# A change to a kernel

A Trainium2 kernel in Tile. Each change is traced through the code before it is run; then its result is given, and at the end why.

## The inputs

From the reference program:

~~~python
D_MODEL = 2048
BATCH = 1
SEQ = 256
DEPTH = 2
HEAD_DIM = 128
ROT_DIM = HEAD_DIM // 4
ROPE_THETA = 500000.0
NORM_EPS = 1e-6
D_FF = 4 * D_MODEL
D_PLE = 256
N_A_LAYERS = DEPTH // 2
N_B_LAYERS = DEPTH - N_A_LAYERS
QBLOCK = 128
NEG_INF = -1e30
FORCE_SCORE = 1e9
TINY = 1e-20
DILATED_GROUPS = ((128, 1), (512, 4), (2048, 16))
HEADS_PER_GROUP_A = D_MODEL // (2 * HEAD_DIM)
NSA_HEADS = D_MODEL // HEAD_DIM
NSA_KV_GROUPS = 4
CMP_LEN = 32
CMP_STRIDE = 16
CMP_HIDDEN = 2 * HEAD_DIM
SLC_LEN = 64
SLC_TOP_N = 16
WIN_LEN = 512
N_NSA_BRANCH = 3
kernel_name = "yoco_dilated_nsa_hybrid"
_drawn_inputs = setup_inputs
def setup_inputs(seed: int = 0) -> dict:
    key = jax.random.key(seed)
    ks = jax.random.split(key, 24)
    f32 = jnp.float32
    def nrm(k, shape, fan_in, scale=1.0):
        return jax.random.normal(k, shape, f32) * (scale * fan_in ** -0.5)
    def gain(k, shape):
        return 1.0 + 0.02 * jax.random.normal(k, shape, f32)
    GA = len(DILATED_GROUPS)
    a_in_cols = 3 * GA * HEADS_PER_GROUP_A * HEAD_DIM
    a_out_rows = HEADS_PER_GROUP_A * HEAD_DIM
    b_q_cols = NSA_HEADS * HEAD_DIM + N_NSA_BRANCH * NSA_HEADS
    kv_cols = 6 * NSA_KV_GROUPS * HEAD_DIM
    return {
        "x": jax.random.normal(ks[0], (BATCH, SEQ, D_MODEL), f32),
        "p": jax.random.normal(ks[1], (DEPTH, BATCH, SEQ, D_PLE), f32),
        "a_w_in": nrm(ks[2], (N_A_LAYERS, D_MODEL, a_in_cols), D_MODEL),
        "a_w_out": nrm(ks[3], (N_A_LAYERS, a_out_rows, D_MODEL), a_out_rows),
        "b_w_qg": nrm(ks[4], (N_B_LAYERS, D_MODEL, b_q_cols), D_MODEL),
        "b_w_out": nrm(ks[5], (N_B_LAYERS, NSA_HEADS * HEAD_DIM, D_MODEL), NSA_HEADS * HEAD_DIM),
        "kv_norm_g": gain(ks[6], (D_MODEL,)),
        "w_kv_shared": nrm(ks[7], (D_MODEL, kv_cols), D_MODEL),
        "cmp_pe_k": 0.1 * jax.random.normal(ks[8], (CMP_LEN, HEAD_DIM), f32),
        "cmp_w1_k": nrm(ks[9], (CMP_LEN * HEAD_DIM, CMP_HIDDEN), CMP_LEN * HEAD_DIM),
        "cmp_w2_k": nrm(ks[10], (CMP_HIDDEN, HEAD_DIM), CMP_HIDDEN, 2.0),
        "cmp_pe_v": 0.1 * jax.random.normal(ks[11], (CMP_LEN, HEAD_DIM), f32),
        "cmp_w1_v": nrm(ks[12], (CMP_LEN * HEAD_DIM, CMP_HIDDEN), CMP_LEN * HEAD_DIM),
        "cmp_w2_v": nrm(ks[13], (CMP_HIDDEN, HEAD_DIM), CMP_HIDDEN, 2.0),
        "attn_norm_g": gain(ks[14], (DEPTH, D_MODEL)),
        "mlp_norm_g": gain(ks[15], (DEPTH, D_MODEL)),
        "mlp_w1": nrm(ks[16], (DEPTH, D_MODEL, D_FF), D_MODEL),
        "mlp_w2": nrm(ks[17], (DEPTH, D_FF, D_MODEL), D_FF, 0.5),
        "ple_norm_g": gain(ks[18], (DEPTH, D_MODEL)),
        "ple_w_gate": nrm(ks[19], (DEPTH, D_MODEL, D_MODEL), D_MODEL),
        "ple_w_proj": nrm(ks[20], (DEPTH, D_PLE, D_MODEL), D_PLE, 0.5),
        "final_norm_g": gain(ks[21], (D_MODEL,)),
    }
def setup_inputs(seed=0):
    import zlib
    import numpy as np
    out = dict(_drawn_inputs(seed))
    spreads = {}
    factors = {'kv_norm_g': 6.148,
     'cmp_pe_k': 4.098,
     'attn_norm_g': 6.448,
     'mlp_norm_g': 3.634,
     'ple_norm_g': 64.0,
     'final_norm_g': 7.596,
     'cmp_pe_v': 8.0}
    for name, (base, spread) in spreads.items():
        noise = np.random.default_rng([zlib.crc32(name.encode()), seed]).standard_normal(out[name].shape)
        drawn = base * np.exp(spread * noise) if base else spread * noise
        out[name] = __import__('jax').numpy.asarray(drawn.astype(out[name].dtype))
    for name, factor in factors.items():
        out[name] = (out[name] * factor).astype(out[name].dtype)
    return out
~~~

## The kernel

This version passes the check below. Parts that the changes do not touch are left out, as marked.

~~~python
import math
from contextlib import ExitStack
import numpy as np
import concourse.bass as bass
import concourse.tile as tile
from concourse import mybir
from concourse._compat import with_exitstack
F32 = mybir.dt.float32
F32R = mybir.dt.float32r
AF = mybir.ActivationFunctionType
ALU = mybir.AluOpType
P = 128
D = 2048
T = 256
KT = D // P
DH = 128
EPS = 1e-6
SCALE = DH ** -0.5
NEG = -1e30
TINY = 1e-20
HA = 8
NGA = 3
HB = 16
GB = 4
# ... lines 25 to 31 stand in the diff
H_BUFS = 20
SPLIT_AHEAD = 3
RAW_BUFS, HI_BUFS, LO_BUFS = 4, 6, 5
G_ATTN, G_MLP, G_PLE, G_KV, G_FIN = 0, 2, 4, 6, 7
def f32(ap):
    return ap.bitcast(F32)
def residues(ap):
    return ap.rearrange("p (n r) -> p r n", r=4)
def lined(ap):
    return ap.rearrange("p (r n) -> p r n", r=4)
class Program:
    def __init__(self):
        self.steps, self.active, self.waiting, self.after = [], [], [], []
    def op(self, fn):
        self.steps.append((None, fn))
    def chunk(self, src, fn, kind="w"):
        self.steps.append(((src, kind), fn))
    def collect(self, fn):
        kept, self.steps = self.steps, []
        fn()
        got, self.steps = self.steps, kept
        return got
    def advance(self):
        started, self.waiting = self.waiting, []
        going = []
        for g in self.active + started:
            try:
                (self.after if next(g) == "tensor" else going).append(g)
            except StopIteration:
                pass
        self.active = going
    def finish_tensor(self):
        after, self.after = self.after, []
        for g in after:
            self.begin(g)
    def until(self, cond):
        for _ in range(100):
            if cond():
                return
            self.advance()
            self.finish_tensor()
        raise RuntimeError("a step waits for what no earlier step makes")
    def begin(self, g):
        try:
            next(g)
            self.active.append(g)
        except StopIteration:
            pass
    def run(self, load, copy, sub):
        units = [u for u, _ in self.steps if u is not None]
        raw, hi, lo = {}, {}, {}
        loaded = at = copied = subbed = 0
        held = {"w": 0, "A": 0}
        for unit, fn in self.steps:
            if unit is None:
                g = fn()
                if g is not None:
# ... lines 89 to 95 stand in the diff
            while loaded < len(units) and loaded <= far:
                src, kind = units[loaded][0], units[loaded][1].replace("F", "w")
                if kind in held:
                    if held[kind] >= {"w": RAW_BUFS, "A": R7_BUFS}[kind]:
                        break
                    held[kind] += 1
                raw[loaded] = load(loaded, src, kind)
                loaded += 1
            def subtract():
                nonlocal subbed
                kind = units[subbed][1]
                lo[subbed] = sub(subbed, raw.pop(subbed), hi[subbed], kind)
                if kind in "wBF":
                    held[{"B": "A", "F": "w"}.get(kind, kind)] -= 1
                subbed += 1
            while copied < loaded and copied <= at + ahead + (ahead > 0):
                kind = units[copied][1]
                if kind in "BC":
                    before = max(n for n in range(copied) if units[n][1] == "DB"["BC".index(kind)])
                    while subbed <= before:
                        subtract()
                hi[copied] = copy(copied, raw[copied], kind)
                copied += 1
            while subbed < copied and subbed <= at + ahead:
                subtract()
            if not starting:
                self.advance()
            self.waiting += fn(hi.pop(at), lo.pop(at)) or []
            self.finish_tensor()
            at += 1
        self.until(lambda: not self.active and not self.waiting)
@with_exitstack
def kernel_body(ctx: ExitStack, tc: tile.TileContext, a: dict, out: bass.AP):
    nc = tc.nc
    ctx.enter_context(tc.manual_schedule())
    prog = Program()
    const = ctx.enter_context(tc.tile_pool(name="const", bufs=1))
    xpool = ctx.enter_context(tc.tile_pool(name="x", bufs=1))
    stat = ctx.enter_context(tc.tile_pool(name="stat", bufs=2))
    tmp = ctx.enter_context(tc.tile_pool(name="tmp", bufs=2))
    xap = ctx.enter_context(tc.tile_pool(name="xa", bufs=KT))
    wpool = ctx.enter_context(tc.tile_pool(name="w", bufs=4))
    pspool = ctx.enter_context(tc.tile_pool(name="ps", bufs=1, space=bass.MemoryType.PSUM))
    cur = {}
    twos = [4]
    def mm(*args, **kw):
        twos[0] = 4
        nc.tensor.matmul(*args, **kw)
    def flip(*args):
        twos[0] = 4
        nc.tensor.transpose(*args)
    def three_twos():
        twos[0] = 3
    def one_two():
        twos[0] = 1
    def open_pool(key):
        es = ExitStack()
        cur[key] = es.enter_context(tc.tile_pool(name=key, reuse_waits="tile", bufs=1))
        cur[key + "/es"] = es
    def close_pool(key):
        cur.pop(key)
        cur.pop(key + "/es").close()
    def bank():
        return pspool.tile([P, 512], F32, tag="mm", name="mm", bufs=4)
    def banks2():
        return pspool.tile([P, 2, 512], F32, tag="at", name="at", bufs=2)
    gains = const.tile([P, 8, KT], F32, name="gains")
    xp = [xpool.tile([P, 2 * T], F32, name=f"x{j}") for j in range(KT // 2)]
    x = [xp[k // 2][:, k % 2 * T:(k % 2 + 1) * T] for k in range(KT)]
# ... lines 165 to 171 stand in the diff
    pair = const.tile([P, 64], F32, name="pair")
    warm = const.tile([P, 1], F32, name="warm")
    nc.scalar.copy(warm, ones[:, :1])
    def load_x(j):
        nc.sync.dma_start(xp[j], a["xT"][:, j * 2 * T:(j + 1) * 2 * T])
    seven = {}
    def load(n, src, kind):
        if kind == "A":
            t = cur["h"].tile([P, 2 * CH], F32, tag="r7", name="r7", bufs=R7_BUFS)
            for i in range(2):
                nc.sync.dma_start(t[:, i * CH:(i + 1) * CH], src[i])
            seven["load"] = t
            return t
# ... lines 185 to 192 stand in the diff
    def pieces(n):
        return [slice(0, CH // 2), slice(CH // 2, CH)] if n == 0 else [slice(0, CH)]
    def part_of(t, kind):
        if kind == "A":
            return t[:, 512:1536]
        if kind == "D":
            return t[:, 1536:]
        return seven["T"]
    def slabs():
        return [next(seven["slabs"]) for _ in range(2)]
    def copy(n, t, kind):
        if kind == "F":
            hi = slabs()
            for i in range(2):
                nc.scalar.copy(hi[i], t[:, i * 512:(i + 1) * 512])
            return hi
        hi = wpool.tile([P, CH], F32R, tag="hi", name="whi", bufs=HI_BUFS)
        if kind != "w":
            src = part_of(t, kind)
# ... lines 212 to 218 stand in the diff
        return hi
    def sub(n, t, hi, kind):
        if kind == "F":
            lo = slabs()
            for i in range(2):
                nc.vector.tensor_sub(lo[i], t[:, i * 512:(i + 1) * 512], f32(hi[i]))
            return lo
        lo = wpool.tile([P, CH], F32R, tag="lo", name="wlo", bufs=LO_BUFS)
        if kind != "w":
            src = part_of(t, kind)
            w = src.shape[1]
            nc.vector.tensor_sub(lo[:, :w], src, f32(hi)[:, :w])
            if kind == "D":
                s = seven["T"] = cur["h"].tile([P, CH], F32, tag="T", name="T", bufs=1)
                b11_22 = t.rearrange("p (a b c) -> p a b c", a=2, b=2)[:, :, 1, :]
                nc.vector.tensor_add(s.rearrange("p (a c) -> p a c", a=2), b11_22,
                                     t[:, None, :512].to_broadcast([P, 2, 512]))
            if kind == "B":
                s = seven["T"]
                nc.vector.tensor_add(s[:, :512], s[:, :512], t[:, 1536:])
# ... lines 239 to 244 stand in the diff
        def __init__(self):
            self.acc, self.n, self.done, self.r = None, 0, 0, None
        def square(self, k, eng=None):
            s = stat.tile([P, T], F32, tag="acc", name="acc") if self.n == 0 else \
                tmp.tile([P, T], F32, tag="sq", name="sq", bufs=3)
            if self.n == 0:
                self.acc = s
            if eng is None:
                nc.scalar.activation(s, x[k], AF.Square)
            else:
                eng.tensor_mul(s, x[k], x[k])
            self.n += 1
            return s
        def add(self, s, eng=None):
            if s is not self.acc:
                (eng or nc.vector).tensor_add(self.acc, self.acc, s)
            self.done += 1
        def column(self, parts):
            ps = banks2()[:, 0, :] if parity[0] else bank()
            for j in range(2):
                for i, p in enumerate(parts):
                    mm(ps[:, j:j + 1], p[:, j * P:(j + 1) * P], ones[:, :1],
                                     start=i == 0, stop=i == len(parts) - 1)
            three_twos()
            return ps
        def root(self, ps):
            self.v, self.z = (stat.tile([P, 2], F32, tag=n, name=n) for n in ("sv", "sz"))
            nc.vector.tensor_scalar(self.v, ps[:, :2], 1.0 / D, EPS, op0=ALU.mult, op1=ALU.add)
            nc.scalar.activation(self.z, self.v, AF.Sqrt)
        def invert(self):
            v, z = self.v, self.z
            y, r = (stat.tile([P, 2], F32, tag=n, name=n) for n in ("sy", "col"))
            nc.vector.reciprocal(y, z)
            nc.vector.tensor_mul(z, y, y)
# ... lines 279 to 287 left out
        def factor(self, roped=False):
            while self.done < KT:
                yield
            yield "tensor"
            ps = self.column([self.acc])
            yield
            self.root(ps)
            yield
            self.invert()
            yield "tensor"
            rp = self.spread(ps)
            yield
            r = stat.tile([P, T], F32, tag="sr", name="sr", bufs=1)
            nc.scalar.copy(r, rp)
            if roped:
                yield
                self.rc = stat.tile([P, T], F32, tag="rc", name="rc", bufs=1)
                self.rs = stat.tile([32, T], F32, tag="rs", name="rs", bufs=1)
                inner, table = (lined, residues) if roped == "residues" else (lined, lined)
                nc.vector.tensor_mul(inner(self.rs), inner(r[:32, :]), table(ropeS))
                nc.vector.tensor_copy(self.rc, r)
                nc.vector.tensor_mul(inner(self.rc[:32, :]), inner(r[:32, :]), table(ropeC))
            self.r = r
        @property
        def rb(self):
            return self.r
    def split_hi(k, gi):
        t = xap.tile([P, 2 * T], F32R, tag="xa", name="xa")
        nc.scalar.activation(t[:, :T], x[k], AF.Identity, scale=gains[:, gi, k:k + 1])
        return t
    def split_lo(t, k, gi):
        nc.vector.scalar_tensor_tensor(t[:, T:], x[k], gains[:, gi, k:k + 1], f32(t[:, :T]),
                                       op0=ALU.mult, op1=ALU.subtract)
    def split_residues(k, gi, to):
        t = xap.tile([P, 2 * T], F32R, tag="xa", name="xa")
# ... lines 323 to 328 stand in the diff
    def split_x(k, gi, to):
        t = split_hi(k, gi)
        yield
        split_lo(t, k, gi)
        to[k] = t
    def renorm(k, gi, to, norm):
        t = split_hi(k, gi)
        s = norm.square(k)
        yield
        split_lo(t, k, gi)
        to[k] = t
        norm.add(s)
    def have(acts, k):
        prog.until(lambda: acts[k] is not None)
        return acts[k]
    def mm_tiles(hi, lo, tiles):
        n = 0
        while n < len(tiles):
            by = 2 if n < 2 * twos[0] else 1
            for ps, col, rhs, first, _ in tiles[n:n + by]:
                nc.tensor.matmul(ps, hi[:, col:col + P], rhs, start=first, stop=False)
            for ps, col, rhs, _, last in tiles[n:n + by]:
                nc.tensor.matmul(ps[:, :T], lo[:, col:col + P], rhs[:, :T], start=False, stop=last)
            n += by
        twos[0] = 0
    def three(ps, hi, lo, col, rhs, first, last):
        mm(ps, hi[:, col:col + P], rhs[:, :T], start=first, stop=False)
        mm(ps, hi[:, col:col + P], rhs[:, T:], start=False, stop=False)
        mm(ps, lo[:, col:col + P], rhs[:, :T], start=False, stop=last)
    def sum_halves(ps):
        s = tmp.tile([P, T], F32, tag="es", name="es", bufs=4)
        nc.scalar.copy(s, ps[:, :T])
        t = tmp.tile([P, T], F32, tag="et", name="et", bufs=7)
        nc.vector.tensor_add(t, ps[:, T:], s)
        return t
    parity = [0]
    def four_banks():
# ... lines 366 to 368 left out
        return [p[:, i, :] for p in (banks2(), banks2()) for i in range(2)]
    def delayed(g, n):
        for _ in range(n):
            yield
        yield from g
    def quad(src, nk, acts, done, hooks=None, single_ring=False, late=False):
        st = []
        for c in range(nk // 2):
# ... lines 377 to 389 left out
            for fn in (hooks or {}).get(c, ()):
                prog.op(fn)
    def single(src, acts, done, mid=(), ring=bank, one_half=False):
        st = []
        for c in range(2):
            def step(hi, lo, c=c):
# ... lines 396 to 400 left out
                if one_half:
                    for ps, col, rhs, first, end in tiles:
                        three(ps[:, :T], hi, lo, col, rhs, first, end)
# ... lines 404 to 410 left out
    def token_major(src, acts, done, hooks=None, ring=bank):
        st = []
        for c in range(KT // 2):
            def step(hi, lo, c=c):
                if c == 0:
                    if ring is bank:
                        st.extend([bank(), bank()])
                    else:
                        b = banks2()
# ... lines 420 to 431 left out
            for fn in (hooks or {}).get(c, ()):
                prog.op(fn)
    def to_head(ps, norm, dst, roped, mark, late=0):
# ... lines 435 to 447 left out
            nc.vector.tensor_mul(sh, sh, norm.rs)
            nc.vector.tensor_add(dst[:32, :], dst[:32, :], sh)
        mark()
    def split_to(dst, src):
        nc.scalar.copy(dst[:, :T], src)
        yield
        nc.vector.tensor_sub(dst[:, T:], src, f32(dst[:, :T]))
    def add_to_x(k, ps):
        nc.vector.tensor_add(x[k], ps[:, :T], x[k])
        nc.vector.tensor_add(x[k], ps[:, T:], x[k])
    def new_x():
        return [None] * KT
    def out_proj(src, nk, oT, gi, to, norm, hooks, single_ring):
        for q in range(4):
            def done(f, ps, q=q):
                add_to_x(4 * q + f, ps)
                yield
                yield from renorm(4 * q + f, gi, to, norm)
            quad(lambda c, q=q: src[q * (nk // 2) + c], nk, oT, done, hooks if q == 0 else None,
                 single_ring and q == 0, "twos" if nk == HA else True)
            if q == 0 and single_ring:
                prog.op(lambda: parity.__setitem__(0, 1))
        if nk == HA:
            prog.op(one_two)
    def mlp(layer, xg, norm, to, norm2, pg):
        h = [None] * (4 * KT)
        kept, forms, acc = {}, {}, []
        def halves(ps):
            s = cur["h"].tile([P, 2 * T], F32, tag="ew", name="ew", bufs=3)
            nc.scalar.copy(s, ps)
            return s
        opened = [0]
        def mono():
            opened[0] += 1
# ... lines 482 to 488 stand in the diff
                t = tmp.tile([P, T], F32, tag="et", name="et", bufs=7)
                nc.vector.tensor_add(t, s[:, :T], s[:, T:])
            else:
                t = sum_halves(ps)
            yield
            while norm.r is None:
                yield
            nc.vector.scalar_tensor_tensor(t, t, 0.0, norm.rb, op0=ALU.max, op1=ALU.mult)
            yield
            nc.scalar.activation(t, t, AF.Square)
            ht = cur["h"].tile([P, 2 * T], F32R, tag="h", name="h", bufs=H_BUFS)
            yield from split_to(ht, t)
            h[k] = ht
            kept[k] = t
            if k % 2 == 0:
                return
            yield
            one, two = kept.pop(k - 1), kept.pop(k)
            a11, a21, a12, a22 = one[:, :P], one[:, P:], two[:, :P], two[:, P:]
            s = cur["h"].tile([P, 2 * T], F32, tag="ew", name="ew", bufs=3)
            d1, s2, s3, s4 = (s[:, i * P:(i + 1) * P] for i in range(4))
            nc.vector.tensor_sub(d1, a21, a22)
            nc.vector.tensor_sub(s3, a11, a21)
            nc.vector.tensor_sub(s2, d1, a11)
            nc.vector.tensor_add(s4, a12, s2)
            yield
            sh = cur["h"].tile([P, 2 * T], F32R, tag="fh", name="fh", bufs=5)
            nc.scalar.copy(sh, s)
            yield
            sl = cur["h"].tile([P, 2 * T], F32R, tag="fl", name="fl", bufs=5)
            nc.vector.tensor_sub(sl, s, f32(sh))
            forms[k // 2] = sh, sl
        def seven_products(j, which):
            def put(i, act, hi, lo, col):
                ah, al = act
                wh, wl = hi[:, col:col + 512], lo[:, col:col + 512]
                ps = acc[(2, 3, 4, 5, 6, 1, 7)[i]]
# ... lines 526 to 534 left out
            def step(hi, lo):
                if which == "A":
                    if j == 0:
                        acc.extend(bank() for _ in range(4))
# ... lines 539 to 542 left out
                elif which == "B":
# ... lines 544 to 553 left out
        def finish():
            p3, p5, p7, p6, p1, p2, p4 = acc[1:]
# ... lines 556 to 572 left out
            for n in range(2):
                flat.append(banks2().rearrange("p a b -> p (a b)"))
# ... lines 575 to 580 left out
            for n in range(2):
                for i in range(2):
                    y = xp[4 + 2 * n + i]
# ... lines 584 to 593 left out
        def down_done(b, k, ps):
            s = halves(ps)
            nc.vector.tensor_add(x[k], s[:, :T], x[k])
            nc.vector.tensor_add(x[k], s[:, T:], x[k])
            if b == NFB - 1:
                yield
                yield from renorm(k, G_PLE + layer, to, norm2)
        def up(k):
            base = layer * 128 + 8 + 2 * (k - 4)
            single(lambda c: a["w1"][base + c], xg, lambda ps: up_done(k, ps), ring=mono)
        def down(b, f):
            base = layer * 64 + 2 * (b * 8 + f)
            single(lambda c: a["w2d"][base + c], Shifted(h, b * KT), lambda ps: down_done(b, f, ps),
                   ring=mono)
        quad(lambda c: a["w1"][layer * 128 + c], KT, xg, lambda f, ps: up_done(f, ps, False),
             {4: [norm.factor]}, late=True)
        order = [("u", k) for k in range(4, KT)]
        for b in range(NFB):
            nxt = [("u", k) for k in range((b + 1) * KT, (b + 2) * KT)] if b < NFB - 1 else []
            d = [("d", b, f) for f in range(8)]
            order += d[:4] + nxt[:4] + d[4:] + nxt[4:]
        parts = [(j, n) for j in range(32) for n in (("AD", "B", "C") if j else ("A", "DB", "C"))]
        made = {("u", k): -3 for k in range(4)}
        made.update((what, n) for n, what in enumerate(order))
        first, last = 2, len(order) - 2
        ready = [3 * sum(made["u", 2 * j + 1] <= n - 3 for j in range(32)) for n in range(last + 1)]
        done = 0
        for n, what in enumerate(order):
            if n == len(order) - 7:
                prog.op(lambda: load_p(layer, pg))
            if what[0] == "u":
                up(what[1])
            else:
                down(*what[1:])
# ... lines 628 to 634 stand in the diff
                for p in which:
                    seven_products(j, p)
                done += 1
        assert done == len(parts)
        prog.op(lambda: parity.__setitem__(0, 0))
    def last_features(layer, pg, xg, norm, norm2, gates):
        xt, kept, st, e = [], [], {}, {}
        feature = slice(D - 512, D)
        one = lambda n: stat.tile([P, 2], F32, tag=n, name=n)
        def products(ps, acts, k, j, wh, wl, first, last):
            t = have(acts, k)
            th, tl = t[:, j * P:(j + 1) * P], t[:, T + j * P:T + (j + 1) * P]
            for lhs, w in ((th, wh), (tl, wh), (th, wl)):
                mm(ps, lhs, w, start=first and lhs is th and w is wh, stop=last and w is wl)
        def projection(hi, lo):
            ps = [bank(), bank()]
            for k in range(2):
                cols = slice(k * 512, (k + 1) * 512)
                for j in range(2):
                    products(ps[j], pg, k, j, hi[:, cols], lo[:, cols], k == 0, k == 1)
            e["p"] = cur["h"].tile([P, CH], F32, tag="T", name="T", bufs=1)
            for j in range(2):
                nc.scalar.copy(e["p"][:, j * 512:(j + 1) * 512], ps[j])
            for j in range(2):
                flat = bank()
                for f in range(4):
                    flip(flat[:, f * P:(f + 1) * P], x[12 + f][:, j * P:(j + 1) * P], ident)
                xt.append(cur["h"].tile([P, 2 * T], F32, tag="ew", name="ew", bufs=3))
                nc.vector.tensor_copy(xt[j], flat)
            e["g"] = cur["h"].tile([P, 2 * T], F32, tag="ew", name="ew", bufs=3)
            nc.gpsimd.dma_start(e["g"], a["gF"])
        def pieces():
            for n in range(12):
                yield cur["h"].tile([P, 2 * T], F32R, tag="h", name="h", bufs=H_BUFS)
            for n in range(5):
                yield cur["h"].tile([P, 2 * T], F32R, tag="fh", name="fh", bufs=5)
                yield cur["h"].tile([P, 2 * T], F32R, tag="fl", name="fl", bufs=5)
            r7 = cur["h"].tile([P, 2 * CH], F32R, tag="r7", name="r7", bufs=R7_BUFS)
            for n in range(4):
                yield r7[:, n * 512:(n + 1) * 512]
        seven["slabs"] = pieces()
# ... lines 676 to 700 left out
        def early():
# ... lines 702 to 707 left out
            for j in range(2):
                mm(ps[:, j:j + 1], norm2.acc[:, j * P:(j + 1) * P], ones[:, :1], start=True, stop=True)
# ... lines 710 to 727 left out
            for n in range(6):
                if n % 2 == 0:
                    yield
                y = xp[n].rearrange("p (k t) -> p k t", k=2)[:, :, :P]
# ... lines 732 to 734 left out
        def rest():
# ... lines 736 to 742 left out
            flat = banks2()
            flat = [flat[:, 0, :], flat[:, 1, :], banks2()[:, 0, :]]
# ... lines 745 to 766 left out
        def second_half(c):
            half(1, c)
            prog.advance()
# ... lines 770 to 781 left out
    def load_p(layer, to):
# ... lines 783 to 786 left out
        for k in range(2):
            t = cur["h"].tile([P, 2 * T], F32R, tag="h", name="h", bufs=H_BUFS)
            yield from split_to(t, s[:, k * T:(k + 1) * T])
            to[k] = t
    def ple(layer, pg, xg, norm, nxt, norm2, last):
        pj = [None] * KT
        pair_of = {}
        def gate_done(k, ps):
# ... lines 795 to 806 left out
            if last or k < 12:
                s = norm2.square(k)
                if last:
# ... lines 810 to 812 left out
            else:
                yield from renorm(k, G_KV, nxt, norm2)
# ... lines 815 to 823 left out
        for q in range(4):
            if q == 2 and last:
# ... lines 826 to 842 left out
            if q == 3 and not last:
# ... lines 844 to 848 left out
            if q == 2 and last:
# ... lines 850 to 854 left out
    def start0():
        ps = bank()
        for _ in range(WARM_UP):
# ... lines 858 to 871 left out
    def square_pair(j):
# ... lines 873 to 877 left out
        nc.scalar.activation(s, xp[j], AF.Square)
# ... lines 879 to 881 left out
        if j == KT // 2 - 1:
            n_a0.acc = stat.tile([P, T], F32, tag="acc", name="acc")
            nc.vector.tensor_add(lined(n_a0.acc), residues(total[:, :T]), residues(total[:, T:]))
# ... lines 885 to 887 left out
    def qk_done(h, i, ps):
# ... lines 889 to 893 left out
        yield from to_head(ps, n_a0, qk[h][:, i * T:(i + 1) * T], True, mark)
# ... lines 895 to 898 left out
        nc.scalar.activation(v, ps, AF.Identity, scale=n_a0.col[:, j:j + 1])
# ... lines 900 to 910 left out
    def a_scores(h):
        prog.until(lambda: ready.get(h) == 6)
        sb = banks2()
# ... lines 914 to 935 left out
    def a_transpose(h):
        prog.until(lambda: h in sm)
        p = sm.pop(h)
        sb = banks2()
# ... lines 940 to 952 left out
    def a_pv(h, wide=False):
# ... lines 954 to 957 left out
        pv = (banks2()[:, 0, :] if wide else bank())[:, :T]
# ... lines 959 to 977 left out
    v_unit(0, hooks, banks2)
# ... lines 979 to 1006 left out
    def start1():
# ... lines 1008 to 1011 left out
        for h in range(0, HB, 2):
# ... lines 1013 to 1015 left out
        open_pool("B")
        pb = cur["B"]
# ... lines 1018 to 1049 left out
    def o_tile():
        return cur["O"].tile([P, 4 * T], F32R, tag="oB", name="oB", bufs=HB // 2)
# ... lines 1052 to 1055 left out
    def raw_quad(n, i, hooks=None):
        def done(f, ps):
            def mark():
                ready[n] = ready.get(n, 0) + 1
            yield from to_head(ps, n_b1, lambda: zt[n][:, f * T:(f + 1) * T], False, mark, f)
        quad(lambda c: a["w_kv"][i * 8 + c], KT, x_kv, done, hooks)
    def key_quad(n, i, which, hooks=None):
        def done(f, ps):
            t = tmp.tile([P, T], F32, tag="et", name="et", bufs=7)
            yield from to_head(ps, n_b1, t, True, lambda: None, 2 * f)
# ... lines 1066 to 1070 left out
            ready[n] = ready.get(n, 0) + 1
        quad(lambda c: a["w_kv"][i * 8 + c], KT, x_kv, done, hooks)
    def value_unit(n, i, hooks=None):
# ... lines 1074 to 1085 left out
        token_major(lambda c: a["w_kv"][i * 8 + c], x_kv, done, hooks, banks2)
    def z_group(n, b):
        prog.until(lambda: ready.get("r" + n) == GB)
# ... lines 1089 to 1110 left out
                if c == 0:
                    st.append(ring()[:, :256])
                for i in range(4):
                    zl = z[:, 4 * (c % 2) + i].rearrange("p a g n -> p (a g n)")
                    cols = slice(i * 256, (i + 1) * 256)
                    mm(st[0], zl, hi[:, cols], start=c == 0 and i == 0, stop=False)
                    mm(st[0], zl, lo[:, cols], start=False, stop=c == 7 and i == 3)
                return [gelu(n, st[0])] if c == 7 else []
            prog.chunk(a["w_c1"][(0 if n == "k" else 8) + c], step)
            if c % 2 == 1:
                m, b = (n, c // 2 + 2) if c < 5 else (then, c // 2 - 2)
                if m:
                    prog.op(lambda m=m, b=b: z_group(m, b))
    def gelu(n, ps):
        s = tmp.tile([P, T], F32, tag="et", name="et", bufs=7)
        nc.scalar.copy(s, ps)
        yield
        yield "tensor"
        y = bank()[:64, :256]
        mm(y, pair, s, start=True, stop=True)
        yield
        t = tmp.tile([64, T], F32, tag="et", name="et", bufs=7)
        u = tmp.tile([64, T], F32, tag="et", name="et", bufs=7)
        nc.scalar.activation(t, y, AF.Square)
        yield
        nc.vector.tensor_scalar(t, t, 0.044715, 1.0, op0=ALU.mult, op1=ALU.add)
        nc.vector.tensor_mul(t, y, t)
        yield
        nc.scalar.activation(t, t, AF.Tanh, scale=math.sqrt(2.0 / math.pi))
        yield
        nc.vector.scalar_tensor_tensor(u, t, 1.0, y, op0=ALU.add, op1=ALU.mult)
        yield
        yield "tensor"
        ps = bank()
# ... lines 1145 to 1155 stand in the diff
            mm(ps[:64, :DH], uT[:, k * 64:(k + 1) * 64], zt["w2_k"][:, k, :],
                             start=k == 0, stop=k == 1)
        yield
        kc = cur["B"].tile([64, DH], F32, name="kc")
        nc.scalar.mul(kc, ps[:64, :DH], 0.5)
        yield
        w = cur["B"].tile([64, 32], F32, name="kcr")
        nc.vector.tensor_mul(w[:, :16], kc[:, 16:32], zt["rcS"][:, :16])
        nc.vector.tensor_mul(w[:, 16:], kc[:, :16], zt["rcS"][:, 16:])
        nc.vector.tensor_mul(kc[:, :32], kc[:, :32], zt["rcC"])
        nc.vector.tensor_add(kc[:, :32], kc[:, :32], w)
        yield
        yield "tensor"
        ps = bank()
        flip(ps[:, :64], kc, ident[:64, :64])
        yield
        for g in range(GB):
            nc.scalar.copy(kt(g, 0)[:, :16], ps[:, 16 * g:16 * g + 16])
        yield
        for g in range(GB):
            nc.vector.tensor_sub(kt(g, 1)[:, :16], ps[:, 16 * g:16 * g + 16], f32(kt(g, 0)[:, :16]))
        ready["kc"] = True
    def comp_v(uT):
        u3, v = kvt["u3"], kvt["vc"]
        dst = u3[:, :, :, :48].rearrange("p g k (n c) -> p g k n c", n=3)
        for k in range(2):
            one = uT[:, k * 64:(k + 1) * 64].rearrange("p (g c) -> p g c", g=GB)
            nc.scalar.mul(dst[:, :, k], one[:, :, None, :].to_broadcast([P, GB, 3, 16]), 0.5)
        yield
        yield "tensor"
        ps = bank()[:64, :]
        for g in range(GB):
            for k in range(2):
                mm(ps[:, g * DH:(g + 1) * DH], u3[:, g, k, :], zt["w2_v"][:, k, :],
                   start=k == 0, stop=k == 1)
        yield
        nc.scalar.copy(v[:64, :], ps)
        yield
        nc.vector.tensor_sub(v[32:48, :], ps[32:48, :], f32(v[32:48, :]))
        ready["vc"] = True
# ... lines 1196 to 1271 left out
    def b_scores(h, ring=bank):
# ... lines 1273 to 1275 left out
        first = ring()
        if ring is not bank:
            first = first[:, 0, :]
        sc = banks2().rearrange("p a b -> p (a b)")
        n0 = 16 + T
        lo0 = 512 - n0
        for qp, kp, go, end in ((0, 0, True, False), (1, 0, False, False), (0, 1, False, True)):
            q0, q1 = (q[:, qp * T + j * P:qp * T + (j + 1) * P] for j in range(2))
            mm(first[:, :n0], q0, kt(g, kp)[:, :n0], start=go, stop=end)
# ... lines 1285 to 1287 left out
        ps = cur["S"]
# ... lines 1289 to 1295 left out
        parts = ((0, ce[:, :16], first[:, :16], kvt["mc"][:, 0, 0, :]),
                 (1, ce[:, 16:], sc[:, lo0:lo0 + 16], kvt["mc"][:, 0, 1, :]),
                 (2, p[:, :P], first[:, 16:16 + P], kvt["m0"]),
                 (4, p[:, P:T], first[:, 16 + P:n0], kvt["m0"]),
                 (3, two(p[:, T:2 * T]), late[:, :, 0, :], two(kvt["m1"])),
                 (5, two(p[:, 2 * T:]), late[:, :, 1, :], two(kvt["m1"])))
        for i, dst, src, mask in parts:
# ... lines 1303 to 1306 left out
        for i, dst, src, mask in parts:
# ... lines 1308 to 1318 left out
        nc.vector.tensor_mul(sums, sums, kvt["gs"].rearrange("p j (b h) -> p h b j", h=HB)[:, h, :3, :])
# ... lines 1320 to 1328 left out
    def b_transpose(h):
        prog.until(lambda: ("b", h) in sm)
        p = sm.pop(("b", h))
        pc = kvt["pc", h % 2]
        tr = banks2().rearrange("p a b -> p (a b)")
        for i, src in enumerate((p[:, :P], p[:, T:T + P], p[:, P:T], p[:, 2 * T:2 * T + P],
                                 f32(pc), p[:, T + P:2 * T], p[:, 2 * T + P:])):
            flip(tr[:, i * P:(i + 1) * P], src, ident)
        yield
        pt = pt_tile()
        pl = cur["S"].tile([P, T], F32, tag="pl", name="pl", bufs=1)
        nc.scalar.copy(pt[:, :6 * P], tr[:, :6 * P])
        nc.scalar.copy(pt[:64, 5 * P:6 * P], tr[64:, 4 * P:5 * P])
        nc.scalar.copy(pl, tr[:, 5 * P:7 * P])
        yield
        nc.vector.tensor_sub(pt[:, 6 * P:10 * P], tr[:, :4 * P], f32(pt[:, :4 * P]))
        sm["bT", h] = pt, pl
    oB = [None] * HB
    def b_pv(h, wide=False):
        prog.until(lambda: ("bT", h) in sm and "vc" in ready)
        g = h // 4
        pt, pl = sm.pop(("bT", h))
        pv = (banks2()[:, 0, :] if wide else bank())[:, :T]
        c = slice(g * DH, (g + 1) * DH)
        for b, v in enumerate((kvt["vs", 0], kvt["vw", 0])):
            high, low = (pt[:, n * P + b * T:n * P + (b + 1) * T] for n in (0, 6))
            for vp, pp in ((0, high), (0, low), (1, high)):
                mm(pv, v[:, vp, c], pp, start=b == vp == 0 and pp is high, stop=False)
            mm(pv[:, P:], kvt[("vs", "vw")[b], 1][:, c], pl[:, b * P:(b + 1) * P],
               start=False, stop=False)
        mm(pv, kvt["vc"][:, c], pt[:, 4 * P:6 * P], start=False, stop=True)
        yield
        o = pairs[h - h % 2][:, h % 2 * 2 * T:(h % 2 + 1) * 2 * T]
        yield from split_to(o, pv)
        oB[h] = o
    for h in range(HB):
        mid = [lambda h=h: b_pv(h - 4)] if h >= 4 else []
        if h >= 3:
            mid.append(lambda h=h: b_transpose(h - 3))
        single(lambda c, h=h: a["w_q"][2 * h + c], x_a1, lambda ps, h=h: q_done(h, ps), mid)
# ... lines 1369 to 1378 stand in the diff
    prog.op(lambda: open_pool("h"))
    mlp(1, x_m1, n_m1, x_p1, n_p1, p1)
    ple(1, p1, x_p1, n_p1, None, n_fin, True)
    prog.run(load, copy, sub)
    close_pool("h")
def _quads(w):
    k, n = w.shape
    return w.reshape(k // 256, 2, P, n // 512, 512).transpose(3, 0, 2, 1, 4).reshape(-1, P, CH)
def _singles(w):
    n = w.shape[1] // P
    return w.reshape(2, 8, P, n, P).transpose(3, 0, 2, 1, 4).reshape(-1, P, CH)
def _sevens(w):
    w = w.reshape(-1, 2, P, 2, 512)
    one = np.concatenate([w[:, 0, :, 1], w[:, 0, :, 0]], 2)
    two = np.concatenate([w[:, 1, :, 0], w[:, 1, :, 1]], 2)
    return np.stack([one, two], 1).reshape(-1, P, CH)
def _feature_major(v):
    k = v.shape[1]
    return v.T.reshape(k // P, P, -1).transpose(1, 0, 2).reshape(P, -1)
def _tables():
    f = np.float32
    inv = f(500000.0) ** (-np.arange(16, dtype=f) * f(2.0 / 32))
    t = np.arange(T)
    def cs(pos):
        ang = pos.astype(f)[:, None] * inv[None, :]
        c, s = np.cos(ang).astype(f), np.sin(ang).astype(f)
        return np.concatenate([c, c], 1), np.concatenate([-s, s], 1)
    c, s = cs(t)
    tab = {"ropeC": c.T, "ropeS": s.T, "ident": np.eye(P, dtype=f)}
    cmp_pos = np.minimum(np.arange(16), 14) * 16 + 31
    c, s = cs(np.tile(cmp_pos, GB))
    tab["rcC"], tab["rcS"] = c, s
    d = t[:, None] - t[None, :]
    valid = [(d >= 0) & (d <= 128), (d >= 0) & (d % 4 == 0), (d >= 0) & (d % 16 == 0)]
# ... lines 1413 to 1424 left out
def _layout(i):
    a = dict(_tables())
    a["xT"] = _feature_major(i["x"][0])
# ... lines 1428 to 1445 left out
    a["w_q"] = _singles(qg[:, :HB * DH])
    gate = np.concatenate([qg[:, HB * DH:], np.zeros((D, 64 - 3 * HB), np.float32)], 1)
# ... lines 1448 to 1455 left out
def kernel(**inputs):
    import concourse.bacc as _bacc
    import concourse.tile as _tile
    from concourse import mybir as _mybir
    from concourse.bass_utils import run_bass_kernel_spmd as _run
# ... lines 1461 to 1473 left out
~~~

## The check

Each version is built for the chip and then run in the instruction-level simulator with its race detector on. The run must end, and the outputs must be finite and agree with the reference within bounds. A version can fail by a data race, a semaphore race, a deadlock, NaN or inf, wrong values, a read of memory that it has not written, or a refusal by the build. The simulator fills memory that was never written with NaN and refuses most reads of bytes that still belong to an earlier tile. Tile gives a tile its slot at its first write; tiles of one tag take their slots in the order in which the code first writes them, while other ready work may be reordered; a deadlock over slots is found when the kernel is built.

## Change 1, to the kernel above

~~~diff
--- before.py
+++ after.py
@@ -25,7 +25,7 @@
 NFB = 4
 CH = 1024
 ROPE_SWAP = [(j + 16) % 32 for j in range(32)]
-WARM_UP = 11
+WARM_UP = 8
 DMA_AHEAD = 7
 DMA_AHEAD_LATER = 10
 R7_BUFS = 2
@@ -89,7 +89,7 @@
                     self.begin(g)
                 continue
             starting = at < KT // 2
-            if starting:
+            if starting and at:
                 self.advance()
             ahead = max(0, min(SPLIT_AHEAD, at - KT // 2 + 2))
             far = at + (DMA_AHEAD if at < 100 else DMA_AHEAD_LATER)
@@ -165,7 +165,7 @@
     ones = const.tile([P, P], F32, name="ones")
     nc.vector.memset(ones, 1.0)
     nc.scalar.dma_start(gains, a["gains"])
-    nc.scalar.dma_start(xp[0], a["xT"][:, :2 * T])
+    nc.sync.dma_start(xp[0][:, :T], a["xT"][:, :T])
     ident = const.tile([P, P], F32, name="ident")
     ropeC = const.tile([32, T], F32, name="ropeC")
     ropeS = const.tile([32, T], F32, name="ropeS")
@@ -185,8 +185,10 @@
         if kind != "w":
             return seven["load"]
         t = wpool.tile([P, CH], F32, tag="raw", name="raw", bufs=RAW_BUFS)
-        for c in pieces(n):
+        for i, c in enumerate(pieces(n)):
             nc.sync.dma_start(t[:, c], src[:, c])
+            if n == i == 0:
+                nc.sync.dma_start(xp[0][:, T:], a["xT"][:, T:2 * T])
         if n < KT // 2 - 1:
             load_x(n + 1)
         return t
@@ -212,7 +214,7 @@
             nc.scalar.copy(hi[:, :src.shape[1]], src)
             return hi
         for c in pieces(n):
-            if n == 0:
+            if n == c.start == 0:
                 nc.vector.tensor_copy(hi[:, c], t[:, c])
             else:
                 nc.scalar.copy(hi[:, c], t[:, c])
@@ -239,6 +241,8 @@
                 nc.vector.tensor_add(s[:, 512:], s[:, :512], t[:, CH:1536])
             return lo
         for c in pieces(n):
+            if n == 0:
+                prog.advance()
             nc.vector.tensor_sub(lo[:, c], t[:, c], f32(hi)[:, c])
         return lo
     class Norm:
@@ -323,6 +327,8 @@
         gain = gains[:, gi, k:k + 1]
         nc.scalar.activation(lined(t[:, :T]), residues(x[k]), AF.Identity, scale=gain)
         yield
+        if k == 1:
+            yield
         nc.vector.scalar_tensor_tensor(lined(t[:, T:]), residues(x[k]), gain, lined(f32(t[:, :T])),
                                        op0=ALU.mult, op1=ALU.subtract)
         to[k] = t
@@ -482,7 +488,7 @@
             if not acc:
                 at = [banks2(), banks2()]
                 acc.extend([at[0][:, 0, :], at[0][:, 1, :], at[1][:, 0, :], at[1][:, 1, :]])
-            return acc[2 if opened[0] == 2 else 0]
+            return acc[{2: 2, 4: 4}.get(opened[0], 0)]
         def up_done(k, ps, alone=True):
             if alone:
                 s = halves(ps)
@@ -628,7 +634,7 @@
             if not first <= n <= last:
                 continue
             spare = min(ready[m] - (m - n) for m in range(n, last + 1) if ready[m] < len(parts) or m == n)
-            even = len(parts) * (n - first + 1) // (last - first + 1)
+            even = math.ceil(len(parts) * (n - first + 1) / (last - first + 1))
             upto = max(done + 1, min(even, spare)) if n < last else len(parts)
             while done < min(upto, len(parts)):
                 j, which = parts[done]
@@ -1145,11 +1151,14 @@
         for k in range(2):
             flip(ps[:, k * 64:(k + 1) * 64], u[:, k * P:(k + 1) * P], ident[:64, :64])
         yield
-        uT = cur["B"].tile([P, P], F32, name="uT", tag="uT", bufs=2)
+        if n == "v":
+            yield from comp_v(ps)
+            return
+        uT = cur["B"].tile([P, P], F32, name="uT", tag="uT", bufs=1)
         nc.scalar.copy(uT, ps[:, :P])
         yield
         yield "tensor"
-        yield from (comp_k(uT) if n == "k" else comp_v(uT))
+        yield from comp_k(uT)
     def comp_k(uT):
         ps = bank()
         for k in range(2):
@@ -1369,10 +1378,10 @@
         if h:
             prog.op(lambda h=h: b_scores(h - 1))
     hooks = {0: [lambda: b_pv(HB - 4, True), lambda: b_transpose(HB - 3)],
-             1: [lambda: b_scores(HB - 1, banks2)],
              2: [lambda: b_pv(HB - 3, True), lambda: b_transpose(HB - 2)],
-             4: [lambda: b_pv(HB - 2, True), lambda: b_transpose(HB - 1)],
-             5: [lambda: b_pv(HB - 1, True)]}
+             3: [lambda: b_scores(HB - 1, banks2)],
+             5: [lambda: b_pv(HB - 2, True), lambda: b_transpose(HB - 1)],
+             6: [lambda: b_pv(HB - 1, True)]}
     out_proj(a["w_oB"], HB, oB, G_MLP + 1, x_m1, n_m1, hooks, True)
     for key in ("S", "B", "O"):
         prog.op(lambda key=key: close_pool(key))
~~~

### Trace

1. The diff, in order.
- `WARM_UP` 11 to 8: the trip count of a loop in `start0`.
- `if starting and at:` drops the advance before unit 0.
- `xp[0]` now arrives in halves on `nc.sync`: columns 0:256 at setup, and 256:512 in `load` at unit 0.
- Unit 0's second `whi` half is copied by ScalarE.
- `sub` calls `prog.advance()` before each of unit 0's two pieces.
- `split_residues` gains a yield for k = 1.
- `mono` returns `acc[4]` on its fourth call.
- `even` becomes a ceiling.
- In `gelu`, n = "v" hands the PSUM bank to `comp_v`; tag `uT` goes from 2 slots to 1.
- `hooks` of the last `out_proj`: scores of head 15 move from c=1 to c=3, later transpose and pv from 4 and 5 to 5 and 6.

2. Writers of `xp[0]`. At setup `nc.sync.dma_start(xp[0][:, :T], ...)` writes 0:256. In `load(0)`, `pieces(0)` gives 0:512 and 512:1024; with i=0, `n == i == 0` holds, so columns 256:512 are loaded between the two weight pieces. For n=1 the test is false. Both halves are written once and together cover all 512 columns.

3. Could something read `x[1]` before `load(0)` emits its DMA? The old top-of-loop advance ran before the loads; for at=0 it is now skipped. The order at at=0 is loads 0 to 3 (`RAW_BUFS` = 4 stops it), copy 0, then `subtract`, whose `sub` advances twice. Generators resumed by those advances are emitted after the DMA. What `start0` emits lies in left-out lines; no printed line reads `x[1]` that early.

4. Advance counts at unit 0. `ahead = max(0, min(3, 0-8+2))` = 0, so `copied <= 0` and one subtract happens. The two advances run outside any other advance; `advance` rebuilds `self.active` and appends to `self.after`, so two calls before `finish_tensor` lose no generator. For k=1 the extra yield postpones the low part by one advance, and `to[1]` stays None until then. The consumer idiom is `have`, which runs `prog.until(lambda: acts[k] is not None)` and advances as needed. Later units have n>0, so `sub` does not advance, and at≥1 keeps the top advance.

5. `n == c.start == 0`: for n=0, c.start=0 takes VectorE and c.start=512 takes ScalarE; for n=1, `1 == 0` is false and ScalarE takes it as before. Both engines read and write SBUF. `sub` for each piece reads exactly the `hi` columns already written, and Tile orders the engines.

6. `mono`, calls 1 to 4. The order list begins u4, u5, u6, u7 at n=0 to 3. Products start at `first` = 2, after u6. Call 1 returns `acc[0]`, call 2 `acc[2]`, call 3 `acc[0]`, call 4 `acc[4]`. Does `acc[4]` exist? `acc` has 4 entries until A with j=0 runs `acc.extend(bank() for _ in range(4))`. At n=2, at least one part runs, and parts[0] is "A". So the list has 8 entries before u7.

7. Could u7 overwrite a product already open in `acc[4]`? `put` maps i=2 to `acc[4]`, and `finish` unpacks `acc[1:]` as p3, p5, p7, p6, ..., so `acc[4]` is p6. Which chunk opens p6? The `put` calls are left out, but the operands are visible. `_sevens` stores W12, W11, W21, W22. A is `t[:, 512:1536]`, W11 and W21; D is W22; B is T as formed at D; C is T after B's `tensor_add` updates. The four stationary differences and the mapping fit A with acc 5 and 6, D with 1, B with 2 and 3, and C with 4 and 7. So C opens p6.

8. Parts by trip with the ceiling. The order list holds 60 ups plus 32 downs, 92 entries; `last` = 90, 89 trips, 96 parts. n=2: ceil(96/89) = 2, so at most A and DB; the floor gave 1. `ready[2]` = 6 and the later minima allow 2. Then u7 runs at n=3. Then ceil(192/89) = 3, and C comes after u7. So `acc[4]` is taken by u7 before C opens it.

9. Is u7's bank read before C's matmul is emitted? u7's last chunk puts `up_done` in `waiting`; the next chunk's `self.advance()` resumes it, and its first statement with `alone` is `s = halves(ps)`, a ScalarE copy. C's `fn` comes after that advance. The same holds for u5 in `acc[2]`: u6's chunk 0 copies it, before B at n=2. Tile then orders C's write behind the read. First writes of the four "mm" tiles remain acc 5, 6, 4, 7, the order A then C gave.

10. Does the ceiling run ahead of its forms? `spare` bounds done by `ready[m] - (m - n)` for later m, so done ≤ `ready[n]`, and ready[n+1]-1 leaves one for the next trip. A middle trip, n=46: ceil(96·45/89) = 49 against floor 48, one part earlier, still capped. At n=last the rest is emitted and `assert done == len(parts)` holds. Earlier use frees `fh`, `fl` and `h` slots sooner, not later.

11. `gelu` for "v". `flip(ps[:, k * 64:...])` writes columns 0:128 of a bank, then yield, then `comp_v` runs `nc.scalar.mul(dst[:, :, k], one...to_broadcast(...), 0.5)` reading them. ScalarE may read PSUM, any dtype, as the Trainium skill's PSUM page states. Columns read are 0:64 and 64:128, all written. The rearrange into (g c) with 4×16 fits 64 columns. The removed copy was an fp32 copy, so values are equal. `comp_v` yields "tensor" before its own matmuls, so dropping the outer yield costs nothing. `uT` is then made once, for "k"; one slot suffices.

12. Hooks. b_scores(15) at c=3 precedes b_transpose(15) at c=5, which waits by `prog.until(("b", 15) in sm)`. b_pv(13) at c=2 uses transpose 13 from c=0; b_pv(14) at c=5 uses transpose 14 from c=2; b_pv(15) at c=6 uses transpose 15 from c=5. Consumption: chunk c takes heads 2c and 2c+1, so chunk 6 needs 12 and 13, chunk 7 needs 14 and 15, the last begun after chunk 6. `have`'s until bridges the remaining yields.

13. "at" slots, two of them. At c=2 pv 13 and transpose 14 take both; at c=3 scores 15 take both again after one chunk advance. Could the pending low subtraction of `split_to` block the slot for ever? It is a VectorE instruction depending only on pv and the ScalarE copy, neither behind the scores matmul on TensorE. Old spacing 0 to 1 had the same neighbours. At c=5, pv 14 and transpose 15 follow scores by two chunks rather than one, and the until completes scores first. c=5 to 6 is the old 4 to 5 spacing.

14. Weighing: no fault follows from printed lines. Riskiest is u7 in `acc[4]`, closed by at most two parts at n=2 and by `halves` being emitted before C; next is the `x[1]` load, guarded by `starting and at`. The residual risk is in the left-out `start0` and slot timing. The forecast is that the version passes.

Verdict before the run: it passes the check (chance of passing: 82 in 100).

### Result

The version read memory that it had not written, or went out of bounds.

~~~text
RuntimeError: Attempt to read data for sbuf tensor x0_79 (id: 7) accessed memory that's uninitialized
~~~

## Trying a fix

The message says that a read of `x0`, the tile `xp[0]`, met bytes not yet written. Setup now fills only columns 0:256; columns 256:512, which are `x[1]`, are written by the `dma_start` inside `load` at unit 0. But `run` executes the steps without a unit first, and `begin` drives each generator to its first yield. `split_residues` reads `x[k]` before its first yield, and `square_pair` reads all of `xp[j]`. Likely the left-out start code begins one of these for `xp[0]` there, so the read precedes the write in program order and waits for nothing. Skipping the advance at unit 0 does not delay a first yield. A repair must write columns 256:512 at setup; the scalar queue does so without delaying the first weight piece on `nc.sync`.

~~~diff
--- before.py
+++ after.py
@@ -167,4 +167,5 @@
     nc.scalar.dma_start(gains, a["gains"])
     nc.sync.dma_start(xp[0][:, :T], a["xT"][:, :T])
+    nc.scalar.dma_start(xp[0][:, T:], a["xT"][:, T:2 * T])
     ident = const.tile([P, P], F32, name="ident")
     ropeC = const.tile([32, T], F32, name="ropeC")
@@ -186,8 +187,6 @@
             return seven["load"]
         t = wpool.tile([P, CH], F32, tag="raw", name="raw", bufs=RAW_BUFS)
-        for i, c in enumerate(pieces(n)):
+        for c in pieces(n):
             nc.sync.dma_start(t[:, c], src[:, c])
-            if n == i == 0:
-                nc.sync.dma_start(xp[0][:, T:], a["xT"][:, T:2 * T])
         if n < KT // 2 - 1:
             load_x(n + 1)
~~~

Both halves of `xp[0]` are now written before any step runs, so every reader follows both DMAs in program order and Tile makes it wait. The halves are disjoint and no tile is added, so space and slots are unchanged. At unit 0 four loads bring `x1` to `x4` before the two advances. The remaining risk is a fault that this one hid: the fourth `mono` call, the moved hooks with the two `at` slots, or `comp_v` reading PSUM. Chance of passing: 85 in 100.

The patched version passed the check.

The run bears out the diagnosis that the late write of columns 256:512 was at fault; it does not show which instruction read them, since where the readers are begun is left out and the try guessed there. The patch cures the fault, in a version not run on a chip. It gives up placing the second half between unit 0's weight pieces; the split of the load remains. Three statements of the try need correction. `run` takes the steps in list order, so only the steps without a unit that stand before unit 0 run ahead of its loads. A repair need not write the columns at setup: a later load would also do if every reader were traced after it. The scalar queue does not by itself keep the copy from delaying the first weight piece, because, as the Trainium skill's page on DMA states, DMAs issued from different engines run on the same 16 DMA engines and interleave.

## Why change 1 failed

Tile takes dependencies from the order in which the code traces instructions. A read traced before its bytes' only writer has nothing to wait for, however the later DMA is placed. Before the change, the setup line `nc.scalar.dma_start(xp[0], a["xT"][:, :2 * T])` wrote the whole tile ahead of every step.

A chip would be harmed too: nothing orders the early read behind the late DMA, so it would take whatever bytes SBUF holds, and what is computed from them would be wrong.

The trace in hindsight. Step 3 went wrong. It asked the right question, then closed it with "no printed line reads `x[1]` that early". That rested on absence: `square_pair` and `split_residues` are both printed with such reads, and the printed `run` and `begin` show that steps with unit None that stand before unit 0 run before it and that `begin` runs a generator to its first yield. Where the two are begun is left out, so the exact reader was not provable, but the deleted setup line had covered any reader and the new DMA did not.

Step 2 is true, but it checked only that both halves are written once, not that each write is traced before its readers. Step 14 counted the `starting and at` guard as protection, though it skips only an advance. Step 7 inferred from the printed operands which product `acc[4]` serves, since the `put` calls are left out; the patched version keeps that change. Step 13 miscounts one distance: before the change, pv 14 and transpose 15 at c=4 stood three chunks after the scores of head 15 at c=1, not one, so the new distance of two is shorter. That has no part in this fault, and the patched version keeps the moved hooks.

To carry over. When a load is moved to a later point of the trace, list every read that needs the loaded bytes, whole-tile reads included, and require that each is traced after the new write; covering all the bytes once does not show that order.
